# A change to a kernel

A Trainium2 kernel in Tile. Each change is traced through the code before it is run; then its result is given, and at the end why.

## The inputs

From the reference program:

~~~python
D_MODEL = 1024
BATCH = 1
SEQ = 1024
DEPTH = 1
GRID_W = 64
CTX_LEN = 256
N_MIXERS = 2
CONV_WIDTH = 3
GLA_HEADS = 4
GLA_DK_TOT = D_MODEL // 2
GLA_DV_TOT = D_MODEL
GLA_DK = GLA_DK_TOT // GLA_HEADS
GLA_DV = GLA_DV_TOT // GLA_HEADS
GLA_GATE_RANK = 16
GLA_TAU = 16.0
GLA_CHUNK = 64
D_FF = -(-8 * D_MODEL // (3 * 256)) * 256
N_ADA = 6
EPS = 1e-6
kernel_name = "hybrid_conv_gla_diffusion_trunk"
_drawn_inputs = setup_inputs
def setup_inputs(seed: int = 0) -> dict:
    key = jax.random.key(seed)
    ks = jax.random.split(key, 24)
    n_conv = (DEPTH + N_MIXERS - 1) // N_MIXERS
    n_gla = DEPTH // N_MIXERS
    nrm = lambda k, shape, s: jax.random.normal(k, shape, jnp.float32) * s
    d = D_MODEL
    return {
        "x": nrm(ks[0], (BATCH, SEQ, d), 1.0),
        "c": nrm(ks[1], (BATCH, d), 1.0),
        "ctx": nrm(ks[2], (BATCH, CTX_LEN, d), 1.0),
        "c_ctx": nrm(ks[3], (d,), 1.0),
        "ada_w": nrm(ks[4], (DEPTH, d, N_ADA * d), 0.5 * d ** -0.5),
        "ada_b": nrm(ks[5], (DEPTH, N_ADA * d), 0.01),
        "norm1_g": 1.0 + nrm(ks[6], (DEPTH, d), 0.02),
        "norm2_g": 1.0 + nrm(ks[7], (DEPTH, d), 0.02),
        "conv_w_in": nrm(ks[8], (n_conv, d, 3 * d), d ** -0.5),
        "conv_w": nrm(ks[9], (n_conv, CONV_WIDTH, d), CONV_WIDTH ** -0.5),
        "conv_w_out": nrm(ks[10], (n_conv, d, d), d ** -0.5),
        "gla_w_in": nrm(ks[11], (n_gla, d, 2 * GLA_DK_TOT + 2 * GLA_DV_TOT), d ** -0.5),
        "gla_b_r": nrm(ks[12], (n_gla, GLA_DV_TOT), 0.01),
        "gla_w_a1": nrm(ks[13], (n_gla, 2, d, GLA_GATE_RANK), d ** -0.5),
        "gla_w_a2": nrm(ks[14], (n_gla, 2, GLA_GATE_RANK, GLA_DK_TOT), GLA_GATE_RANK ** -0.5),
        "gla_b_a": nrm(ks[15], (n_gla, 2, GLA_DK_TOT), 0.01),
        "gla_norm_g": 1.0 + nrm(ks[16], (n_gla, GLA_DV), 0.02),
        "gla_w_out": nrm(ks[17], (n_gla, GLA_DV_TOT, d), GLA_DV_TOT ** -0.5),
        "ffn_w_in": nrm(ks[18], (DEPTH, d, 2 * D_FF), d ** -0.5),
        "ffn_w_out": nrm(ks[19], (DEPTH, D_FF, d), D_FF ** -0.5),
        "final_g": 1.0 + nrm(ks[20], (d,), 0.02),
    }
def setup_inputs(seed=0):
    import zlib
    import numpy as np
    out = dict(_drawn_inputs(seed))
    spreads = {}
    factors = {'ada_b': 3.418, 'norm1_g': 4.455, 'norm2_g': 34.029, 'final_g': 8.688}
    for name, (base, spread) in spreads.items():
        noise = np.random.default_rng([zlib.crc32(name.encode()), seed]).standard_normal(out[name].shape)
        drawn = base * np.exp(spread * noise) if base else spread * noise
        out[name] = __import__('jax').numpy.asarray(drawn.astype(out[name].dtype))
    for name, factor in factors.items():
        out[name] = (out[name] * factor).astype(out[name].dtype)
    return out
~~~

## The kernel

This version passes the check below.

~~~python
import itertools
from contextlib import ExitStack, nullcontext
import concourse.bass as bass
import concourse.tile as tile
from concourse import mybir
from concourse.masks import make_identity
from concourse._compat import with_exitstack
F32 = mybir.dt.float32
F32R = mybir.dt.float32r
AF = mybir.ActivationFunctionType
ALU = mybir.AluOpType
ENG = mybir.EngineType
P = 128
H = 512
GRID_W = 64
EPS = 1e-6
TERMS = ((0, 0), (0, 1), (1, 0))
@with_exitstack
def trunk_kernel(ctx: ExitStack, tc: tile.TileContext, x, c, ada_w, ada_b, norm1_g, norm2_g,
                 conv_w_in, conv_w, conv_w_out, ffn_w_in, ffn_w_out, final_g, out):
    nc = tc.nc
    x, out = x[0], out[0]
    T, D = x.shape
    KD = D // P
    KH = KD // 2
    NT = T // P
    TH = H // P
    FF = ffn_w_out.shape[1]
    NF = FF // P
    FH = NF // 2
    ada_w = ada_w[0]
    conv_w_in, conv_w_out, conv_w = conv_w_in[0], conv_w_out[0], conv_w[0]
    ffn_w_in, ffn_w_out = ffn_w_in[0], ffn_w_out[0]
    cst = ctx.enter_context(tc.tile_pool(name="cst", bufs=1))
    sb = ctx.enter_context(tc.tile_pool(name="sb", bufs=1))
    dram = ctx.enter_context(tc.tile_pool(name="dram", bufs=1, space=bass.MemoryType.DRAM))
    psp = ctx.enter_context(tc.tile_pool(name="psp", bufs=8, space=bass.MemoryType.PSUM))
    def f(ap):
        return ap.bitcast(F32)
    def t_s(name, shape, dt=F32):
        return sb.tile(shape, dt, name=name, tag="s", bufs=32)
    def t_sr(name, shape):
        return t_s(name, shape, F32R)
    def t_wop(name, shape):
        return sb.tile(shape, F32R, name=name, tag="wop", bufs=8)
    def t_wraw(name, shape):
        return sb.tile(shape, F32, name=name, tag="wraw", bufs=5)
    def t4(name, shape=None):
        return sb.tile(shape or [P, D], F32, name=name, tag="t4", bufs=3)
    def t2(name, shape=None):
        return sb.tile(shape or [P, H], F32, name=name, tag="t2", bufs=6)
    def tiny(name):
        return sb.tile([P, 1], F32, name=name, tag="tiny", bufs=8)
    def bank(name):
        return psp.tile([P, H], F32, name=name, tag="ps")
    def sub(o, a, b):
        return nc.vector.tensor_tensor(o, a, b, op=ALU.subtract)
    def add(o, a, b):
        return nc.vector.tensor_tensor(o, a, b, op=ALU.add)
    def mul(o, a, b):
        return nc.vector.tensor_tensor(o, a, b, op=ALU.mult)
    def split(hi, lo, raw):
        nc.scalar.copy(hi, raw)
        sub(lo, raw, f(hi))
    def in_order(*engines):
        return tc.manual_schedule(engines=set(engines))
    ident = cst.tile([P, P], F32, name="ident")
    ones = cst.tile([P, 1], F32, name="ones")
    mhalf = cst.tile([P, 1], F32, name="mhalf")
    def rows_of(name, vectors):
        rows = t2(name)[:, :P]
        nc.vector.memset(rows, 0.0)
        for r, queue, v in vectors:
            v = v.rearrange("o (k p) -> (o k) p", p=P)
            queue.dma_start(rows[r:r + v.shape[0], :], v)
        return rows
    def columns_of(name, n, rows):
        ps = bank(f"{name}_ps")
        nc.tensor.transpose(ps[:, :P], rows, ident)
        cols = cst.tile([P, n], F32, name=name)
        nc.vector.tensor_copy(cols, ps[:, :n])
        return cols
    R_C, R_G1, R_AB, R_G2, R_CW = 0, KD, 2 * KD, 0, KD
    rows1 = rows_of("rows1", ((R_C, nc.scalar, c), (R_AB, nc.scalar, ada_b), (R_G1, nc.gpsimd, norm1_g)))
    make_identity(nc, ident)
    nc.gpsimd.memset(ones, 1.0)
    nc.gpsimd.memset(mhalf, -0.5)
    rows2 = rows_of("rows2", ((R_G2, nc.gpsimd, norm2_g), (R_CW, nc.gpsimd, conv_w)))
    nc.scalar.activation(rows1[:KD, :], rows1[:KD, :], AF.Silu)
    cols = columns_of("cols", 8 * KD, rows1)
    cs, g1c, ab = cols[:, R_C:R_C + KD], cols[:, R_G1:R_G1 + KD], cols[:, R_AB:]
    ab1 = cst.tile([P, 6 * KD], F32, name="ab1")
    nc.vector.tensor_scalar(ab1, ab, 1.0, None, op0=ALU.add)
    aw = ada_w.rearrange("(k p) (j d) -> p k j d", p=P, j=6)
    class Ada:
        def __init__(self, j0, nj, d0, w, tiles, accs=1):
            self.j0, self.d0, self.w = j0, d0, w
            self.name = f"ada{j0}_{d0}"
            self.acc = [t2(f"{self.name}_acc{i}", [P, nj, w]) for i in range(accs)]
            kk = D // (nj * w)
            self.rows = []
            for k0 in range(0, KD, kk):
                raw = next(tiles)(f"{self.name}_w{k0}", [P, kk, nj, w])
                for j in range(nj):
                    self.last_load = nc.sync.dma_start(raw[:, :, j, :], aw[:, k0:k0 + kk, j0 + j, d0:d0 + w]).ins
                self.rows += [raw[:, i] for i in range(kk)]
            self.done = 0
        def sums(self, n=KD):
            for k in range(self.done, min(self.done + n, KD)):
                acc, by = self.acc[k % len(self.acc)], cs[:, k:k + 1]
                if k < len(self.acc):
                    nc.vector.tensor_scalar(acc, self.rows[k], by, None, op0=ALU.mult)
                else:
                    nc.vector.scalar_tensor_tensor(acc, self.rows[k], by, acc, op0=ALU.mult, op1=ALU.add)
                self.done = k + 1
        def total(self):
            self.ps = []
            for i in range(self.w // P):
                ps = bank(f"{self.name}_ps{i}")
                for j in range(2):
                    for n, acc in enumerate(self.acc):
                        nc.tensor.matmul(ps[:, j:j + 1], lhsT=acc[:, j, i * P:(i + 1) * P], rhs=ones,
                                         start=n == 0, stop=n == len(self.acc) - 1)
                self.ps.append(ps)
        def columns(self, i, g, scale, shift):
            ps, k, j0 = self.ps[i], self.d0 // P + i, self.j0
            nc.vector.tensor_scalar(scale[:, k:k + 1], ps[:, 1:2], ab1[:, (j0 + 1) * KD + k:(j0 + 1) * KD + k + 1],
                                    g[:, k:k + 1], op0=ALU.add, op1=ALU.mult)
            nc.vector.tensor_scalar(shift[:, k:k + 1], ps[:, 0:1], ab[:, j0 * KD + k:j0 * KD + k + 1], None, op0=ALU.add)
        def row(self, to):
            ps = bank(f"{self.name}_ps")
            nc.tensor.matmul(ps[0:1, :], lhsT=ones, rhs=self.acc[0][:, 0, :], start=True, stop=True)
            b = t2(f"{self.name}_b")
            nc.gpsimd.dma_start(b[0:1, :], ada_b[0:1, self.j0 * D + self.d0:self.j0 * D + self.d0 + self.w])
            add(b[0:1, :], ps[0:1, :], b[0:1, :])
            nc.gpsimd.dma_start(to[:, self.d0:self.d0 + self.w], b[0:1, :])
    scale1, shift1, scale2, shift2 = [cst.tile([P, KD], F32, name=n) for n in ("scale1", "shift1", "scale2", "shift2")]
    def rstd_of(sums, name):
        ms = tiny(f"{name}_ms")
        nc.gpsimd.tensor_scalar(ms, sums, 1.0 / D, EPS, op0=ALU.mult, op1=ALU.add)
        r = tiny(f"{name}_r")
        nc.gpsimd.tensor_tensor(r, ms, mhalf, op=ALU.pow)
        return r
    QUARTER = {(0, 0): "11", (0, 1): "12", (1, 0): "21", (1, 1): "22"}
    A = {}
    def a_tiles(name, kp):
        A[name, kp] = [t_sr(f"A{name}{s}{kp}", [P, 2, H]) for s in "hl"]
        return A[name, kp]
    def operand(name, kp, raw):
        split(*a_tiles(name, kp), raw)
    xT = [[t_s(f"xT{h}_{kp}", [P, 2, H]) for kp in range(KH)] for h in range(2)]
    class Tokens:
        def __init__(self, t):
            self.t, self.h, self.i, self.ps = t, t // TH, t % TH, {}
            self.x = t_s(f"x{t}", [P, D])
            nc.sync.dma_start(self.x, x[t * P:(t + 1) * P, :])
        def squares(self):
            self.ss = tiny(f"x{self.t}_ss")
            nc.scalar.activation(xT[1][self.i].rearrange("p k t -> p (k t)"), self.x, AF.Square, accum_out=self.ss)
        def rstd(self):
            self.r = rstd_of(self.ss, f"x{self.t}")
        def scale(self):
            if self.h == 0 or self.i > 1:
                nc.vector.tensor_scalar(self.x, self.x, self.r, None, op0=ALU.mult)
            else:
                nc.scalar.mul(self.x, self.x, self.r)
        def transposes(self, g):
            self.ps[g] = bank(f"xT{self.t}_{g}")
            for i in range(4):
                k = 4 * g + i
                nc.tensor.transpose(self.ps[g][:, i * P:(i + 1) * P], self.x[:, k * P:(k + 1) * P], ident)
        def copies(self, g, vector=(False, False)):
            for kp, vector in zip((2 * g, 2 * g + 1), vector):
                o = xT[self.h][kp][:, :, self.i * P:(self.i + 1) * P]
                src = self.ps[g][:, (kp % 2) * 2 * P:(kp % 2 + 1) * 2 * P].rearrange("p (k t) -> p k t", k=2)
                if vector:
                    nc.vector.tensor_copy(o, src)
                else:
                    nc.scalar.copy(o, src)
    def h_of(k, h):
        hi, lo = A[QUARTER[h, k // KH], k % KH // 2]
        return hi[:, k % 2, :], lo[:, k % 2, :]
    def modulate1(k, h):
        o = xT[h][k // 2][:, k % 2, :]
        nc.scalar.activation(o, o, AF.Identity, scale=scale1[:, k:k + 1], bias=shift1[:, k:k + 1])
        nc.scalar.copy(h_of(k, h)[0], o)
    def low1(k, h):
        hi, lo = h_of(k, h)
        sub(lo, xT[h][k // 2][:, k % 2, :], f(hi))
    C0 = 2
    JS = (2, 1, 0)
    for h in range(1):
        for kp in range(2):
            a_tiles("11", kp), a_tiles("12", kp)
    w0, w0raw, ps0 = [None] * KD, [None] * KD, {}
    def load0(k):
        w0raw[k] = t_wraw(f"w0r_{k}", [P, 3, C0 * P])
        nc.sync.dma_start(w0raw[k], conv_w_in[k * P:(k + 1) * P, :].rearrange("p (j n) -> p j n", j=3)[:, :, :C0 * P])
    def high0(k):
        w0[k] = [(t_sr if k % 2 else t_wop)(f"w0{s}_{k}", [P, 3, C0 * P]) for s in "hl"]
        nc.scalar.copy(w0[k][0], w0raw[k])
    def low0(k):
        sub(w0[k][1], w0raw[k], f(w0[k][0]))
    def term0(k, h, cts=range(C0)):
        for ct in cts:
            for j in JS:
                if k == 0:
                    ps0[ct, j, h] = bank(f"u{ct}_{j}_{h}")
                for i, (wi, hi) in enumerate(TERMS):
                    mm = nc.tensor.matmul(ps0[ct, j, h], lhsT=w0[k][wi][:, j, ct * P:(ct + 1) * P], rhs=h_of(k, h)[hi],
                                          start=(k == 0 and i == 0), stop=(k == KD - 1 and i == 2))
        return mm.ins
    vd = dram.tile([KD, P, T], F32, name="vd")
    def convolve(ct, u, cv):
        cw = [cwc[:, t * KD + ct:t * KD + ct + 1] for t in range(3)]
        nc.scalar.mul(cv, u, cw[1])
        u3 = u.rearrange("p (r w) -> p r w", w=GRID_W)
        cv3 = cv.rearrange("p (r w) -> p r w", w=GRID_W)
        nc.vector.scalar_tensor_tensor(cv3[:, :, 1:], u3[:, :, :-1], cw[0], cv3[:, :, 1:], op0=ALU.mult, op1=ALU.add)
        nc.vector.scalar_tensor_tensor(cv3[:, :, :-1], u3[:, :, 1:], cw[2], cv3[:, :, :-1], op0=ALU.mult, op1=ALU.add)
    first = {}
    def gated0(ct, h):
        u = first[ct, h] = t2(f"u{ct}_{h}")
        nc.scalar.copy(u, ps0[ct, 2, h])
        mul(u, ps0[ct, 1, h], u)
    def mixed0(ct, h):
        cv = t2(f"cv{ct}_{h}")
        convolve(ct, first[ct, h], cv)
        mul(cv, ps0[ct, 0, h], cv)
        nc.gpsimd.dma_start(vd[ct, :, h * H:(h + 1) * H], cv)
    class Pair:
        PLAN = {"P1": ("X", "11"), "P6": ("X", "S2"), "P7": ("X", "S3"), "P4": ("X", "22"), "P2": ("Y", "12"),
                "P5": ("Z", "S1"), "P3": ("Z", "S4")}
        def __init__(self, name, columns, tile=t_wop):
            self.name, self.w, self.banks, self.raw, self.done = name, {}, {}, [], []
            for j, src in enumerate(columns):
                raw = t_wraw(f"wr_{name}_{j}", [P, KD, P])
                self.last_load = nc.sync.dma_start(raw, src.rearrange("(k p) n -> p k n", p=P)).ins
                self.raw.append(raw)
            self.weight("P1", self.raw[0][:, :KH, :], tile)
            self.weight("P2", self.raw[0][:, KH:, :], tile)
        def weight(self, pname, raw, tile=t_wop):
            w = self.w[pname] = tile(f"B{pname}_{self.name}", [P, 2, KH, P])
            split(w[:, 0], w[:, 1], raw)
        def weights(self, tile=t_wop):
            (b11, b21), (b12, b22) = [(raw[:, :KH, :], raw[:, KH:, :]) for raw in self.raw]
            sub(b11, b12, b11)
            self.weight("P5", b11, tile)
            self.weight("P3", b22)
            sub(b12, b22, b12)
            sub(b22, b22, b11)
            self.weight("P6", b22, tile)
            self.weight("P7", b12, tile)
            sub(b21, b21, b22)
            self.weight("P4", b21, tile)
        def products(self, *names):
            for name in names:
                into, aname = self.PLAN[name]
                first = into not in self.banks
                if first:
                    self.banks[into] = bank(f"{into}_{self.name}")
                ps, w = self.banks[into], self.w[name]
                for kp in range(2):
                    for kk in range(2):
                        for i, (wi, hi) in enumerate(TERMS):
                            mm = nc.tensor.matmul(ps, lhsT=w[:, wi, 2 * kp + kk, :], rhs=A[aname, kp][hi][:, kk, :],
                                                  start=(first and kp == 0 and kk == 0 and i == 0),
                                                  stop=(kp == 1 and kk == 1 and i == 2),
                                                  skip_group_check=not first)
                self.last_mm = mm.ins
                self.done.append(name)
                self.after(name, ps)
        def after(self, name, ps):
            if name == "P1":
                self.e = t4(f"e_{self.name}")
                self.p1, self.u2 = self.e[:, :H], self.e[:, H:]
                nc.scalar.copy(self.p1, ps)
            elif name == "P6":
                nc.scalar.copy(self.u2, ps)
            elif name == "P7":
                self.u3 = t2(f"u3_{self.name}")
                nc.scalar.copy(self.u3, ps)
                if "Z" in self.banks:
                    self.c22(self.banks["Z"], self.u3)
            elif name == "P5" and "P7" in self.done:
                self.c22(ps, self.u3)
            elif name == "P2":
                self.c11(ps, self.p1)
            elif name == "P4":
                self.c21(ps)
            elif name == "P3":
                self.c12(ps, self.u2)
                self.finish()
        def finish(self):
            pass
    def in_turn(pairs, count, between=None):
        prev, pairs = None, itertools.islice(pairs, count)
        for p in itertools.chain(pairs, [None]):
            started = p is not None and "X" in p.banks
            if p is not None:
                if started and "P6" not in p.w:
                    p.weights()
                p.products("P6" if started else "P1")
            if prev is not None:
                prev.products("P4", "P3")
                if between:
                    between(prev)
            if p is not None:
                count -= 1
                if "P6" not in p.w:
                    p.weights()
                for name in ("P2", "P6", "P5", "P7") if count else ("P6", "P2", "P7", "P5"):
                    if name not in p.done:
                        p.products(name)
            prev = p
    class Mix(Pair):
        def __init__(self, ct, j, prev):
            self.ct, self.j, self.prev = ct, j, prev
            self.o = prev.o if prev else {}
            super().__init__(f"m{ct}_{j}", [conv_w_in[:, j * D + (ct + i) * P:j * D + (ct + i + 1) * P] for i in range(2)],
                             t_sr if ct == C0 and j > 0 else t_wop)
        def to(self, i, h):
            if self.j == 2 and i not in self.o:
                self.o[i] = t_s(f"u{self.ct + i}", [P, 2, H])
            return self.o[i][:, h, :]
        def c11(self, ps, p1):
            if self.j == 2:
                add(self.to(0, 0), ps, p1)
            else:
                add(p1, ps, p1)
                mul(self.to(0, 0), self.to(0, 0), p1)
        def c21(self, ps):
            if self.j == 2:
                nc.scalar.copy(self.to(0, 1), ps)
            else:
                mul(self.to(0, 1), ps, self.to(0, 1))
        def c22(self, ps, u3):
            if self.j == 2:
                add(self.to(1, 1), ps, u3)
            else:
                add(u3, ps, u3)
                mul(self.to(1, 1), self.to(1, 1), u3)
        def c12(self, ps, u2):
            if self.j == 2:
                add(self.to(1, 0), ps, u2)
            else:
                add(u2, ps, u2)
                mul(self.to(1, 0), self.to(1, 0), u2)
        def finish(self):
            if self.j == 1:
                for i in range(2):
                    cv = t_s(f"cv{self.ct + i}", [P, 2, H])
                    convolve(self.ct + i, self.o[i].rearrange("p h t -> p (h t)"), cv.rearrange("p h t -> p (h t)"))
                    self.o[i] = cv
            elif self.j == 0:
                for i in range(2):
                    nc.gpsimd.dma_start(vd[self.ct + i].rearrange("p (h t) -> p h t", h=2), self.o[i])
    def operands(raw):
        s1 = [t_wraw(f"S1_{kp}", [P, 2, H]) for kp in range(2)]
        for kp in range(2):
            add(s1[kp], raw[1][kp], raw[1][kp + 2])
            operand("S1", kp, s1[kp])
        yield
        for kp in range(2):
            sub(s1[kp], s1[kp], raw[0][kp])
            operand("S2", kp, s1[kp])
        yield
        for kp in range(2):
            sub(raw[1][kp], raw[0][kp], raw[1][kp])
            operand("S3", kp, raw[1][kp])
        yield
        for kp in range(2):
            sub(raw[0][kp + 2], raw[0][kp + 2], s1[kp])
            operand("S4", kp, raw[0][kp + 2])
        yield
    def mixes():
        for ct in range(C0, KD, 2):
            p = None
            for j in JS:
                p = Mix(ct, j, p)
                yield p
    with in_order(ENG.SP, ENG.DVE, ENG.Activation, ENG.PE):
        xs = [Tokens(t) for t in range(TH)]
        spans = [(0, 1, (t_s, t_s)), (1, 1, (t_s, t_s)), (2, 2, (t4, t4, t4, t_wraw)), (4, 2, (t_s,) * 4),
                 (6, 2, (t4, t4, t4, t_wraw))]
        def piece():
            k, n, tiles = spans.pop(0)
            p = Ada(0, 2, k * P, n * P, iter(tiles), 2)
            p.ks = range(k, k + n)
            for kk in p.ks:
                load0(kk)
            return p
        def columns(p):
            if KD - 1 in p.ks:
                high0(KD - 1)
            for i, k in enumerate(p.ks):
                p.columns(i, g1c, scale1, shift1)
                modulate1(k, 0)
                if KD - 1 not in p.ks:
                    high0(k + 1)
        p, r = piece(), piece()
        for i in range(TH):
            xs[i].squares()
            xs[i].rstd()
        for i in range(TH):
            if i == TH - 1:
                p.sums(3)
            xs[i].scale()
            for g in range(2):
                xs[i].transposes(g)
                if i < TH - 1:
                    xs[i].copies(g)
        p.sums()
        high0(0)
        for g in range(2):
            xs[-1].copies(g)
        low0(0)
        p.total()
        columns(p)
        while r:
            then = piece() if spans else None
            n = KD // len(p.ks)
            for k in p.ks:
                r.sums(n)
                low1(k, 0)
                low0(k + 1)
                if k == p.ks[-1]:
                    r.total()
                term0(k, 0)
            if not then:
                xs = [Tokens(TH + i) for i in range(TH)]
                for i in range(TH):
                    xs[i].squares()
                    xs[i].rstd()
            columns(r)
            p, r = r, then
        for i in range(TH):
            xs[i].scale()
        low0(KD - 1)
        low1(KD - 2, 0)
        low1(KD - 1, 0)
        mix = mixes()
        def transposed(i):
            for g in range(2):
                xs[i].transposes(g)
                xs[i].copies(g, (False, True))
        cols2 = columns_of("cols2", 4 * KD, rows2)
        g2c, cwc = cols2[:, R_G2:R_G2 + KD], cols2[:, R_CW:]
        term0(KD - 2, 0)
        transposed(0), transposed(1)
        two = [next(mix) for _ in range(2)]
        term0(KD - 1, 0)
        gated0(0, 0)
        transposed(2), transposed(3)
        mixed0(0, 0)
        two[0].products("P1")
        gated0(1, 0)
        two[1].products("P1")
        mixed0(1, 0)
        for m in two:
            m.products("P2")
    for kp in range(2):
        a_tiles("21", kp), a_tiles("22", kp)
    for k in range(KD):
        modulate1(k, 1)
        low1(k, 1)
        term0(k, 1)
    ops = operands(xT)
    next(ops)
    for ct in range(C0):
        gated0(ct, 1)
        mixed0(ct, 1)
    for _ in ops:
        pass
    g_rows = [dram.tile([1, D], F32, name=f"g{n}_row") for n in (1, 2)]
    pieces = [(2, 1, 0, H), (2, 1, H, H)] + [(3, 2, d0, 2 * P) for d0 in range(0, D, 2 * P)]
    pending = []
    small = itertools.cycle([t_wraw])
    def finish_piece(p=None):
        a = pending.pop(0)
        with tc.issue_after(p.last_mm) if p else nullcontext():
            if a.j0 == 3:
                a.total()
                for i in range(len(a.ps)):
                    a.columns(i, g2c, scale2, shift2)
            else:
                a.row(g_rows[a.j0 == 5])
    def start_piece(p):
        with tc.issue_after(p.last_load):
            a = Ada(*pieces.pop(0), small)
        a.sums()
        pending.append(a)
    def between_mixes(p):
        if pending and p.j == 2:
            finish_piece(p)
        if pending and p.j == 0:
            finish_piece(p)
        if pieces and p.j != 1:
            start_piece(p)
    in_turn(itertools.chain(two, mix), 9, between_mixes)
    wo = []
    for k in range(KD):
        raw = t_wraw(f"wor_{k}", [P, D])
        nc.sync.dma_start(raw, conv_w_out[k * P:(k + 1) * P, :])
        wo.append([t_sr(f"wo{s}_{k}", [P, D]) for s in "hl"])
        split(*wo[k], raw)
    g1 = t_wraw("g1", [P, D])
    nc.gpsimd.dma_start(g1, g_rows[0].broadcast_to([P, D]))
    x1d = dram.tile([T, D], F32, name="x1d")
    h2 = [[None] * KH, [None] * KH]
    def h2_of(t, xn):
        h, ts = t // TH, slice((t % TH) * P, (t % TH + 1) * P)
        for g in range(2):
            ps2 = bank(f"x1T{t}_{g}")
            for i in range(4):
                k = 4 * g + i
                nc.tensor.transpose(ps2[:, i * P:(i + 1) * P], xn[:, k * P:(k + 1) * P], ident)
            for i in range(4):
                k = 4 * g + i
                if t % TH == 0 and k % 2 == 0:
                    h2[h][k // 2] = t_s(f"h2_{k}_{h}", [P, 2, H])
                o, src = h2[h][k // 2][:, k % 2, ts], ps2[:, i * P:(i + 1) * P]
                if i % 2:
                    nc.scalar.activation(o, src, AF.Identity, scale=scale2[:, k:k + 1], bias=shift2[:, k:k + 1])
                else:
                    nc.vector.tensor_scalar(o, src, scale2[:, k:k + 1], shift2[:, k:k + 1], op0=ALU.mult, op1=ALU.add)
    def v_tile(t, parts):
        hi, lo = [t_wop(f"v{s}_t{t}", [P, KD, P]) for s in "hl"]
        for a, b in parts:
            nc.sync.dma_start(f(lo[:, a:b, :]), vd[a:b, :, t * P:(t + 1) * P].rearrange("k p t -> p k t"))
            split(hi[:, a:b, :], lo[:, a:b, :], f(lo[:, a:b, :]))
        return hi, lo
    ys, vt, xr = {}, {}, {}
    def y_steps(t, ks, at=None, then=None):
        if t not in ys:
            ys[t] = [bank(f"y{t}_{n}") for n in range(2)]
        for k in ks:
            for n in range(2):
                for i, (vi, wi) in enumerate(TERMS):
                    mm = nc.tensor.matmul(ys[t][n], lhsT=vt[t][vi][:, k, :], rhs=wo[k][wi][:, n * H:(n + 1) * H],
                                          start=(k == 0 and i == 0), stop=(k == KD - 1 and i == 2))
            if k == at:
                with tc.issue_after(mm.ins):
                    then()
    def residual(t):
        xt = t4(f"xr{t}")
        nc.sync.dma_start(xt, x[t * P:(t + 1) * P, :])
        x1 = t4(f"x1_{t}")
        last = t == NT - 1
        ss = [tiny(f"x1_{t}_ss{n}") for n in range(1 + last)]
        for n in range(2):
            ns = slice(n * H, (n + 1) * H)
            mul(x1[:, ns], ys[t][n], g1[:, ns])
            add(x1[:, ns], x1[:, ns], xt[:, ns])
            if last:
                nc.scalar.activation(xt[:, ns], x1[:, ns], AF.Square, accum_out=ss[n])
        if last:
            add(ss[0], ss[0], ss[1])
        else:
            nc.scalar.activation(xt, x1, AF.Square, accum_out=ss[0])
        nc.gpsimd.dma_start(x1d[t * P:(t + 1) * P, :], x1)
        r = rstd_of(ss[0], f"x1_{t}")
        if last:
            nc.vector.tensor_scalar(xt[:, :H], x1[:, :H], r, None, op0=ALU.mult)
            nc.scalar.mul(xt[:, H:], x1[:, H:], r)
        else:
            nc.scalar.mul(xt, x1, r)
        xr[t] = xt
    K0 = KD - 2
    for t in range(2):
        vt[t] = v_tile(t, ((0, K0), (K0, KD)))
        y_steps(t, range(K0))
    while pending:
        finish_piece()
    for t in range(2):
        vt[t + 2] = v_tile(t + 2, ((0, KD),))
        y_steps(t, range(K0, KD))
        residual(t)
    for t in range(2, NT):
        if t + 2 < NT:
            vt[t + 2] = v_tile(t + 2, ((0, KD),))
        def then():
            h2_of(t - 1 if t > 2 else 0, xr[t - 1 if t > 2 else 0])
        y_steps(t, range(KD), 6 if t == 3 else 4, then)
        if t == 2:
            h2_of(1, xr[1])
        residual(t)
        if t == TH + 1:
            for kp in range(2):
                operand("11", kp, h2[0][kp])
    for kp in range(2):
        operand("12", kp, h2[0][kp + 2])
    class Gate(Pair):
        def __init__(self, ft):
            self.ft = ft
            super().__init__(f"f{ft}", [ffn_w_in[:, j * FF + ft * P:j * FF + (ft + 1) * P] for j in range(2)])
        def c11(self, ps, p1):
            self.sa = t2(f"sa_{self.ft}")
            add(self.sa, ps, p1)
            nc.scalar.activation(self.sa, self.sa, AF.Silu)
        def c21(self, ps):
            self.sc = t2(f"sc_{self.ft}")
            nc.scalar.activation(self.sc, ps, AF.Silu)
        def c22(self, ps, u3):
            add(u3, ps, u3)
        def c12(self, ps, u2):
            add(u2, ps, u2)
        def finish(self):
            at = self.at = t_s(f"a_{self.ft}", [P, 2, H])
            mul(at[:, 1, :], self.u3, self.sc)
            mul(at[:, 0, :], self.u2, self.sa)
    ad = {n: dram.tile([FH, P, H], F32, name=f"ad_{n}") for n in ("11", "12", "22", "S1", "S2", "S3", "S4")}
    acts = {}
    sums_left = []
    def spill(p):
        i = p.ft % FH
        acts[p.ft] = p.at
        if p.ft < FH:
            nc.gpsimd.dma_start(ad["11"][i], p.at[:, 0, :])
            return
        nc.gpsimd.dma_start(ad["12"][i], p.at[:, 0, :])
        nc.gpsimd.dma_start(ad["22"][i], p.at[:, 1, :])
        if i == FH - 1:
            sums_left.append(i)
        else:
            spill_sums(i)
    def spill_sums(i):
        a, at = acts.pop(i), acts.pop(i + FH)
        sx, sy = t_s(f"asx_{i}", [P, 2, H]), t_s(f"asy_{i}", [P, 2, H])
        add(sx[:, 0, :], a[:, 1, :], at[:, 1, :])
        sub(sx[:, 1, :], sx[:, 0, :], a[:, 0, :])
        sub(sy[:, 0, :], a[:, 0, :], a[:, 1, :])
        sub(sy[:, 1, :], at[:, 0, :], sx[:, 1, :])
        nc.gpsimd.dma_start(ad["S1"][i], sx[:, 0, :])
        nc.gpsimd.dma_start(ad["S2"][i], sx[:, 1, :])
        nc.gpsimd.dma_start(ad["S3"][i], sy[:, 0, :])
        nc.gpsimd.dma_start(ad["S4"][i], sy[:, 1, :])
    order = [ft for i in range(FH) for ft in (i, i + FH)]
    two = [Gate(ft) for ft in order[:2]]
    for p in two:
        p.weights(t_sr)
    three = two + [Gate(order[2])]
    three[2].weights()
    for p in two:
        p.products("P1")
    h2_of(NT - 1, xr[NT - 1])
    three[2].products("P1")
    for p in three:
        p.products("P2")
    ops = operands(h2)
    next(ops)
    for p in three:
        p.products("P5")
    next(ops)
    for p in two:
        p.products("P6")
    next(ops)
    for p in two:
        p.products("P7")
    for kp in range(2):
        operand("22", kp, h2[1][kp + 2])
    for p in two:
        p.products("P4")
    next(ops)
    for p in two:
        p.products("P3")
        spill(p)
    pieces += [(5, 1, 0, H), (5, 1, H, H)]
    def between_gates(p):
        spill(p)
        if pending:
            finish_piece(p)
        elif pieces:
            start_piece(p)
    in_turn(itertools.chain(three[2:], map(Gate, order[3:])), NF - 2, between_gates)
    queued = []
    def load(o, src):
        with tc.issue_after(queued[-1]) if queued else nullcontext():
            queued.append(nc.sync.dma_start(o, src).ins)
    ksteps = [(k, min(2, FH - k)) for k in range(0, FH, 2)]
    wq = {"11": (0, 0), "12": (0, 1), "21": (1, 0), "22": (1, 1)}
    tchain = {}
    def wsource(pname, k, n):
        def part(name, where=t_wraw):
            o = where(f"w3_{pname}_{name}_{k}", [P, 2, H])
            kh, nh = wq[name]
            r0 = (kh * FH + k) * P
            load(o[:, :n], ffn_w_out[r0:r0 + n * P, nh * H:(nh + 1) * H].rearrange("(k p) n -> p k n", p=P))
            return o[:, :n]
        if pname == "P1":
            return part("11")
        if pname == "P2":
            o = part("21")
            sub(tchain[k], o, tchain[k])
            return o
        if pname == "P3":
            return part("22")
        if pname == "P5":
            tchain[k] = part("12", t_s)
            sub(tchain[k], tchain[k], part("11"))
        elif pname == "P6":
            sub(tchain[k], part("22"), tchain[k])
        elif pname == "P7":
            o = part("22")
            sub(o, o, part("12"))
            return o
        return tchain[k]
    top, bot = [None] * TH, [None] * TH
    L, R = slice(0, H), slice(H, D)
    def x1_part(t, name, cols, tile):
        x1 = tile(f"{name}{t}", [P, cols.stop - cols.start])
        load(x1, x1d[t * P:(t + 1) * P, cols])
        return x1
    def residual_part(t, z, to, x1, cols):
        mul(to, z, g2[:, cols])
        add(to, to, x1)
        i = 2 * t + (cols is R)
        nc.scalar.activation(x1, to, AF.Square, accum_out=parts[:, i:i + 1])
    parts = cst.tile([P, 2 * NT], F32, name="parts")
    x1b = [None] * TH
    def top_left(t):
        zl = top[t][:, L]
        residual_part(t, zl, zl, x1_part(t, "x1l", L, t2), L)
        mul(zl, zl, fg[:, L])
    def rstd_sum(t):
        s = tiny(f"z{t}_ss")
        add(s, parts[:, 2 * t:2 * t + 1], parts[:, 2 * t + 1:2 * t + 2])
        return rstd_of(s, f"z{t}")
    def epilogue(pname, t, z):
        if pname == "P1":
            top[t] = t_s(f"top{t}", [P, D])
            nc.scalar.copy(top[t][:, L], z)
        elif pname == "P5":
            bot[t] = t_s(f"bot{t}", [P, D])
            nc.scalar.copy(bot[t][:, R], z)
        elif pname == "P6":
            nc.scalar.copy(top[t][:, R], z)
        elif pname == "P2":
            add(top[t][:, L], z, top[t][:, L])
            add(top[t][:, R], top[t][:, R], bot[t][:, R])
            if t < 2:
                top_left(t)
        elif pname == "P7":
            nc.scalar.copy(bot[t][:, L], z)
            x1 = x1b[t] = x1_part(t + TH, "x1", slice(0, D), t_s)
            zr = bot[t][:, R]
            add(zr, bot[t][:, L], zr)
            residual_part(t + TH, zr, zr, x1[:, R], R)
            mul(zr, zr, fg[:, R])
            if t >= 2:
                top_left(t)
        elif pname == "P3":
            zr = top[t][:, R]
            add(zr, z, zr)
            residual_part(t, zr, zr, x1_part(t, "x1r", R, t2), R)
            r = rstd_sum(t)
            nc.vector.scalar_tensor_tensor(zr, zr, r, fg[:, R], op0=ALU.mult, op1=ALU.mult)
            nc.scalar.mul(top[t][:, L], top[t][:, L], r)
            nc.gpsimd.dma_start(out[t * P:(t + 1) * P, :], top[t])
        else:
            zl, rows = bot[t][:, L], out[(t + TH) * P:(t + TH + 1) * P]
            residual_part(t + TH, z, zl, x1b[t][:, L], L)
            r = rstd_sum(t + TH)
            nc.vector.scalar_tensor_tensor(zl, zl, r, fg[:, L], op0=ALU.mult, op1=ALU.mult)
            nc.scalar.mul(bot[t][:, R], bot[t][:, R], r)
            nc.sync.dma_start(rows[:, L], zl)
            nc.scalar.dma_start(rows[:, R], bot[t][:, R])
    zx = [None] * TH
    done = None
    for pname, aname in (("P1", "11"), ("P5", "S1"), ("P6", "S2"), ("P2", "12"), ("P7", "S3"), ("P3", "S4"), ("P4", "22")):
        into_x = pname in ("P1", "P6", "P7", "P4")
        fresh = pname == "P1" or not into_x
        zs = zx if into_x else [None] * TH
        if fresh:
            zs[:] = [bank(f"z{pname}_{t}") for t in range(TH)]
        ops = []
        final = pname == "P4"
        def weights3(k, n):
            wr = wsource(pname, k, n)
            wt = t_sr if final and k >= 8 else t_wop
            w = [wt(f"w3{s}_{pname}_{k}", [P, 2, H])[:, :n] for s in "hl"]
            nc.scalar.copy(w[0], wr)
            return w, wr
        def tokens3(k, n):
            hi, lo = [t_sr(f"a3{s}_{pname}_{k}", [P, 2, H])[:, :n] for s in "hl"]
            load(f(lo), ad[aname][k:k + n].rearrange("k p t -> p k t"))
            nc.scalar.copy(hi, f(lo))
            return (hi, lo), f(lo)
        def low3(k):
            for (hi, lo), raw in ops[k // 2]:
                sub(lo, raw, f(hi))
        def steps(t, k):
            (a, _), (w, _) = ops[k // 2]
            for i, (ai, wi) in enumerate(TERMS):
                mm = nc.tensor.matmul(zs[t], lhsT=a[ai][:, k % 2, t * P:(t + 1) * P], rhs=w[wi][:, k % 2, :],
                                      start=(fresh and k == 0 and i == 0), stop=(k == FH - 1 and i == 2),
                                      skip_group_check=not fresh)
            return mm.ins
        early = {k: weights3(k, n) for k, n in ksteps[:2]} if pname == "P1" else {}
        group = TH - 1 if final else TH
        for k, n in ksteps:
            ops.append((tokens3(k, n), early.get(k) or weights3(k, n)))
            if k >= 2:
                low3(k - 2)
                while sums_left:
                    spill_sums(sums_left.pop())
                for kk in range(k - 2, k):
                    for t in range(group):
                        steps(t, kk)
                if done and k // 2 - 1 < TH:
                    epilogue(done[0], k // 2 - 1, done[1][k // 2 - 1])
            if pname == "P6" and k == 4:
                g2, fg = t_s("g2", [P, D]), t_s("fg", [P, D])
                load(g2, g_rows[1].broadcast_to([P, D]))
                load(fg, final_g.rearrange("(o d) -> o d", o=1).broadcast_to([P, D]))
        low3(FH - 1)
        for t in range(group):
            mm = steps(t, FH - 1)
        if final:
            for t in range(group):
                epilogue(pname, t, zs[t])
            with tc.issue_after(mm):
                for k in range(FH):
                    steps(TH - 1, k)
            epilogue(pname, TH - 1, zs[TH - 1])
        done = (pname, zs)
_INS = ["x", "c", "ada_w", "ada_b", "norm1_g", "norm2_g", "conv_w_in", "conv_w", "conv_w_out",
        "ffn_w_in", "ffn_w_out", "final_g"]
_OUTS = [((1, 1024, 1024), "float32")]
def kernel(**inputs):
    import numpy as _np
    import concourse.bacc as _bacc
    import concourse.tile as _tile
    from concourse import mybir as _mybir
    from concourse.bass_utils import run_bass_kernel_spmd as _run
    nc = _bacc.Bacc("TRN2", target_bir_lowering=False, num_devices=1)
    arrays, args = {}, []
    for name in _INS:
        a = _np.ascontiguousarray(inputs[name])
        arrays[f"in_{name}_dram"] = a
        args.append(nc.dram_tensor(f"in_{name}_dram", a.shape, _mybir.dt.from_np(a.dtype), kind="ExternalInput").ap())
    for i, (shape, dtype) in enumerate(_OUTS):
        dt = _mybir.dt.from_np(_np.dtype(dtype))
        args.append(nc.dram_tensor(f"out_{i}_dram", shape, dt, kind="ExternalOutput").ap())
    with _tile.TileContext(nc) as tc:
        trunk_kernel(tc, *args)
    r = _run(nc, [arrays], core_ids=[0])
    got = tuple(r.results[0][f"out_{i}_dram"] for i in range(len(_OUTS)))
    return got[0]
~~~

## The check

Each version is built for the chip and then run in the instruction-level simulator with its race detector on. The run must end, and the outputs must be finite and agree with the reference within bounds. A version can fail by a data race, a semaphore race, a deadlock, NaN or inf, wrong values, a read of memory that it has not written, or a refusal by the build. The simulator fills memory that was never written with NaN and refuses most reads of bytes that still belong to an earlier tile. Tile gives a tile its slot at its first write; tiles of one tag take their slots in the order in which the code first writes them, while other ready work may be reordered; a deadlock over slots is found when the kernel is built.

## Change 1, to the kernel above

~~~diff
--- before.py
+++ after.py
@@ -594,6 +594,10 @@
         def __init__(self, ft):
             self.ft = ft
             super().__init__(f"f{ft}", [ffn_w_in[:, j * FF + ft * P:j * FF + (ft + 1) * P] for j in range(2)])
+        def weights(self, tile=t_wop):
+            super().weights(tile)
+            if self.ft == order[-1]:
+                start_output()
         def c11(self, ps, p1):
             self.sa = t2(f"sa_{self.ft}")
             add(self.sa, ps, p1)
@@ -672,7 +676,6 @@
             finish_piece(p)
         elif pieces:
             start_piece(p)
-    in_turn(itertools.chain(three[2:], map(Gate, order[3:])), NF - 2, between_gates)
     queued = []
     def load(o, src):
         with tc.issue_after(queued[-1]) if queued else nullcontext():
@@ -705,6 +708,28 @@
             sub(o, o, part("12"))
             return o
         return tchain[k]
+    PRODUCTS = {"P1": "11", "P5": "S1", "P6": "S2", "P2": "12", "P7": "S3", "P3": "S4", "P4": "22"}
+    def weights3(pname, k, n):
+        wr = wsource(pname, k, n)
+        wt = t_sr if pname == "P4" and k >= 8 else t_wop
+        hi, lo = [wt(f"w3{s}_{pname}_{k}", [P, 2, H])[:, :n] for s in "hl"]
+        nc.scalar.copy(hi, wr)
+        return hi, lo, wr
+    def tokens3(pname, k, n):
+        hi, lo = [t_sr(f"a3{s}_{pname}_{k}", [P, 2, H])[:, :n] for s in "hl"]
+        load(f(lo), ad[PRODUCTS[pname]][k:k + n].rearrange("k p t -> p k t"))
+        nc.scalar.copy(hi, f(lo))
+        return hi, lo, f(lo)
+    def low3(hi, lo, raw):
+        sub(lo, raw, f(hi))
+    early = {}
+    def start_output():
+        for k, n in ksteps[:2]:
+            early[k] = tokens3("P1", k, n), weights3("P1", k, n)
+            if k == 0:
+                for operand3 in early[k]:
+                    low3(*operand3)
+    in_turn(itertools.chain(three[2:], map(Gate, order[3:])), NF - 2, between_gates)
     top, bot = [None] * TH, [None] * TH
     L, R = slice(0, H), slice(H, D)
     def x1_part(t, name, cols, tile):
@@ -760,14 +785,20 @@
         else:
             zl, rows = bot[t][:, L], out[(t + TH) * P:(t + TH + 1) * P]
             residual_part(t + TH, z, zl, x1b[t][:, L], L)
+            if t == TH - 1:
+                zf = t2("zf")
+                mul(zf, zl, fg[:, L])
             r = rstd_sum(t + TH)
-            nc.vector.scalar_tensor_tensor(zl, zl, r, fg[:, L], op0=ALU.mult, op1=ALU.mult)
+            if t == TH - 1:
+                nc.vector.tensor_scalar(zl, zf, r, None, op0=ALU.mult)
+            else:
+                nc.vector.scalar_tensor_tensor(zl, zl, r, fg[:, L], op0=ALU.mult, op1=ALU.mult)
             nc.scalar.mul(bot[t][:, R], bot[t][:, R], r)
             nc.sync.dma_start(rows[:, L], zl)
             nc.scalar.dma_start(rows[:, R], bot[t][:, R])
     zx = [None] * TH
     done = None
-    for pname, aname in (("P1", "11"), ("P5", "S1"), ("P6", "S2"), ("P2", "12"), ("P7", "S3"), ("P3", "S4"), ("P4", "22")):
+    for pname in PRODUCTS:
         into_x = pname in ("P1", "P6", "P7", "P4")
         fresh = pname == "P1" or not into_x
         zs = zx if into_x else [None] * TH
@@ -775,33 +806,23 @@
             zs[:] = [bank(f"z{pname}_{t}") for t in range(TH)]
         ops = []
         final = pname == "P4"
-        def weights3(k, n):
-            wr = wsource(pname, k, n)
-            wt = t_sr if final and k >= 8 else t_wop
-            w = [wt(f"w3{s}_{pname}_{k}", [P, 2, H])[:, :n] for s in "hl"]
-            nc.scalar.copy(w[0], wr)
-            return w, wr
-        def tokens3(k, n):
-            hi, lo = [t_sr(f"a3{s}_{pname}_{k}", [P, 2, H])[:, :n] for s in "hl"]
-            load(f(lo), ad[aname][k:k + n].rearrange("k p t -> p k t"))
-            nc.scalar.copy(hi, f(lo))
-            return (hi, lo), f(lo)
-        def low3(k):
-            for (hi, lo), raw in ops[k // 2]:
-                sub(lo, raw, f(hi))
+        def low(k):
+            for operand3 in ops[k // 2]:
+                low3(*operand3)
         def steps(t, k):
-            (a, _), (w, _) = ops[k // 2]
+            a, w = ops[k // 2]
             for i, (ai, wi) in enumerate(TERMS):
                 mm = nc.tensor.matmul(zs[t], lhsT=a[ai][:, k % 2, t * P:(t + 1) * P], rhs=w[wi][:, k % 2, :],
                                       start=(fresh and k == 0 and i == 0), stop=(k == FH - 1 and i == 2),
                                       skip_group_check=not fresh)
             return mm.ins
-        early = {k: weights3(k, n) for k, n in ksteps[:2]} if pname == "P1" else {}
         group = TH - 1 if final else TH
         for k, n in ksteps:
-            ops.append((tokens3(k, n), early.get(k) or weights3(k, n)))
+            now = early.pop(k, None)
+            ops.append(now or (tokens3(pname, k, n), weights3(pname, k, n)))
             if k >= 2:
-                low3(k - 2)
+                if k > 2 or pname != "P1":
+                    low(k - 2)
                 while sums_left:
                     spill_sums(sums_left.pop())
                 for kk in range(k - 2, k):
@@ -813,7 +834,7 @@
                 g2, fg = t_s("g2", [P, D]), t_s("fg", [P, D])
                 load(g2, g_rows[1].broadcast_to([P, D]))
                 load(fg, final_g.rearrange("(o d) -> o d", o=1).broadcast_to([P, D]))
-        low3(FH - 1)
+        low(FH - 1)
         for t in range(group):
             mm = steps(t, FH - 1)
         if final:
~~~

### Trace

1. The diff, in order.
 - `Gate.weights`: calls `super().weights(tile)`, then `start_output()` for `order[-1]`.
 - The last `in_turn(...)` moves below `queued`, `load`, `ksteps`, `wsource` and the new helpers.
 - New `PRODUCTS`, `weights3`, `tokens3`, `low3`, `early`, `start_output`: tags `s`, `wop`, `wraw`; DRAM `ad["11"]`; SP loads.
 - `epilogue` P4: for `t == TH - 1` a new `zf` (tag `t2`), a multiply, and a `tensor_scalar`.
 - Output loop: iterates `PRODUCTS`; `low(k)` replaces `low3(k)`; `early.pop`; the low step at k=2 of P1 is skipped.

2. Sizes. D_FF = 11*256 = 2816, so NF = 22 and FH = 11. `ksteps` = (0,2),(2,2),(4,2),(6,2),(8,2),(10,1). `order` = 0,11,1,12,...,10,21, so `order[-1]` is 21.

3. Is `start_output` called exactly once, with its names bound? The first gates call `p.weights(t_sr)` and `three[2].weights()`; their `ft` values are 0, 11 and 1, and `order` is already assigned. `in_turn` gets 1 + 19 = 20 pairs against `NF - 2` = 20, so gate 21 is the last. Its X bank is absent at entry, so P1 runs first. Gate 10 then runs P4 and P3 and is spilled, and `if "P6" not in p.w: p.weights()` runs once for gate 21. `queued`, `load`, `tchain`, `wq` and `early` all stand above the moved call. Names are bound.

4. Who writes the DRAM bytes? `tokens3("P1", 0, 2)` reads `ad["11"][0:2]` and the second reads `[2:4]`. `spill` writes `ad["11"][i]` for ft 0 to 3, all traced long before gate 21. DMA queues do not order this read after the write by themselves, but the DRAM tile belongs to a pool, so the read after write is tracked. Nothing later writes `ad["11"]`; gate 21 writes `"12"` and `"22"`.

5. Tag `s`, 32 slots. Seven operands (11, 12, S1, S2, S3, 22, S4) hold 4 tiles each = 28. For pair 9 there are `at` of 9 and 20 plus `asx_9`, `asy_9`: 32. These four go when their spill DMAs end, which wait on nothing later. At `start_output` the live tiles are 28 + `at` of gate 10 = 29, and operand 11 has its last reader in gate 21's P1, already traced earlier: 25 once that is done. The four early token tiles make 29. Could `at` of gate 21, first written after them, be a link of a cycle? The token tiles need only DRAM data and slots from gate 10's side or P1; none needs gate 21's finish. `at` of 21 makes 30, and by then its P2 to P7 have released operands. `asx_10` and `asy_10` come after all 28 are releasable. No cycle in this tag.

6. Tag `wop`, 8 slots. Gate 21 writes P1, P2, P5, P3, P6, P7, P4 = 7. P1's product is traced before, so its slot comes free. `w3h_P1_0` and `w3l_P1_0` then fill 8. `w3h_P1_2` is the ninth live tile: it waits for a release, and the next products are P6, P2, P7, P5. Does P6 need that ACT copy? P6 reads `w["P6"]`, split before `start_output`, and A S2; its bank X exists; its follow-up is `nc.scalar.copy(self.u2, ps)` into `e`, allocated at P1. Should that follow-up be queued behind the waiting ACT copy, the copy waits only for the P6 matmuls, not for the follow-up. P2, P7 and P5 write Y, X and Z. P7 rewrites X after `u2` is copied, so P7 could sit behind the ACT copy, but the P6 release suffices for the copy. `w3l_P1_2` is first written by `low(2)` at k=4, after `w3h_P1_4`; by then gate 21's weights are releasable by P4 and P3, which depend on none of these tiles.

7. The DVE side of the same point. `low3` for k=0 waits for two loads and two ACT copies. Those copies come before the k=2 copy in code and need slots counted free: the seven gate tiles minus P1 leave two. Thus even DVE work behind it, such as `c11`, follows without a ring.

8. Tag `wraw`, 5 slots. Gate 21 holds 2 until `weights` has split them; earlier gates' raws are finished. `w3_P1_11_0` and `w3_P1_11_2` take 2, for 4. The k=2 one lives until `low(2)`, and k=4 adds another. It fits. The gpsimd piece (j0=5) is started and finished in the first few gates, so it is absent here.

9. SP ordering. The first `load` has no edge; each later one is put after `queued[-1]`. No Gate constructor follows `start_output`, so weight loads are not behind the chain. Within a step the order is now tokens then weights, with no dependency reversed.

10. The loop by hand, P1. k=0: `early.pop(0)` gives a tuple, appended; nothing else. k=2: popped; `k > 2 or pname != "P1"` is false, and operand 0's lows were already subtracted in `start_output`, so `steps` at 0 and 1 read written lows. k=4: fresh tokens and weights; `low(2)` runs on `ops[1]`, then steps 2 and 3. Last: k=10 runs `low(8)`; afterwards `low(10)` takes `ops[5]`, with n=1, and `steps(t, 10)` reads index 0. For P5 onwards `early` is empty and k=2 does run `low(0)`. No low is doubled or missed; a doubled low on tokens would matter since raw aliases lo.

11. Shapes of entries: `ops` holds `(hi, lo, raw)` pairs; `a, w = ops[k // 2]` and `a[ai]` with ai in {0,1} picks hi or lo. `low3(*operand3)` matches three arguments. `weights3` keeps `t_sr` for P4 with k>=8. `PRODUCTS` keeps the sequence P1, P5, P6, P2, P7, P3, P4 and the pairings with 11, S1, S2, 12, S3, S4, 22.

12. PSUM: z banks are first written in `steps`, which stay after gate 21's P3. `start_output` opens no bank, and start flags are unchanged.

13. `zf`: `t2` has 6 slots; `x1l` and `x1r` tiles have ended readers by then, and the sole reader of `zf` follows it. `mul(zf, zl, fg[:, L])` reads `zl` written by `residual_part`; `tensor_scalar(zl, zf, r, None, mult)` gives zl*fg*r, the same product up to rounding. The ACT Square reads old `zl`, and `r` depends on that Square's sum, so the overwrite comes after it. Operands are F32 in SBUF with a [P,1] scalar, which the Trainium skill gives as a legal scalar operand read per partition.

14. Weighing. No fault was met. The riskiest new access is the ninth `wop` tile `w3h_P1_2`, written while gate 21's weights are live; it is closed by `("P6", "P2", "P7", "P5")`, whose first product needs nothing of it. Second is the skipped low step, closed by `if k == 0:` in `start_output`. The forecast is that the version passes.

Verdict before the run: it passes the check (chance of passing: 88 in 100).

### Result

The version passed the check.

## Why change 1 passed

A near version read memory that it had not written, or went out of bounds:

~~~text
RuntimeError: Attempt to read data for psum tensor zP1_0_6218 (id: 176) accessed memory that's potentially conflicting with
  - X_f20_5768 (line 55, id: 167)
~~~

From that version to this one:

~~~diff
--- before.py
+++ after.py
@@ -786,6 +786,12 @@
             zl, rows = bot[t][:, L], out[(t + TH) * P:(t + TH + 1) * P]
             residual_part(t + TH, z, zl, x1b[t][:, L], L)
+            if t == TH - 1:
+                zf = t2("zf")
+                mul(zf, zl, fg[:, L])
             r = rstd_sum(t + TH)
-            nc.vector.scalar_tensor_tensor(zl, zl, r, fg[:, L], op0=ALU.mult, op1=ALU.mult)
+            if t == TH - 1:
+                nc.vector.tensor_scalar(zl, zf, r, None, op0=ALU.mult)
+            else:
+                nc.vector.scalar_tensor_tensor(zl, zl, r, fg[:, L], op0=ALU.mult, op1=ALU.mult)
             nc.scalar.mul(bot[t][:, R], bot[t][:, R], r)
             nc.sync.dma_start(rows[:, L], zl)
@@ -815,6 +821,7 @@
             now = early.pop(k, None)
             ops.append(now or (tokens3(pname, k, n), weights3(pname, k, n)))
-            if k > 2 or k == 2 and pname != "P1":
-                low(k - 2)
+            if k >= 2:
+                if k > 2 or pname != "P1":
+                    low(k - 2)
                 while sums_left:
                     spill_sums(sums_left.pop())
~~~

The delicate place is the k=2 trip of P1. `start_output` has already subtracted the lows for k=0, so that trip must skip `low(0)`: on the tokens `raw` is `f(lo)`, and a second subtraction would spoil them. It must still run everything else. The outer `if k >= 2:` keeps `steps(t, 0)` and `steps(t, 1)`, and only `low(k - 2)` stands under `if k > 2 or pname != "P1":`.

The near version had one guard, `if k > 2 or k == 2 and pname != "P1":`, over the whole body. In P1 at k=2 it skipped both steps, and with them, for each `zP1_` bank, the only matmul for which `start=(fresh and k == 0 and i == 0)` is true. The first matmul into `zP1_0` was then at k=2 without start. It accumulated onto a bank whose contents were still `X_f20`'s, which is the pair the message names. The other `zP1_` banks would likely meet the same fault (not run).

The deciding rule comes from the message, that an accumulating matmul reads its bank. It also comes from the Trainium skill's PSUM page: without `first_mm` a matmul adds wherever the has-written bit is set. The differing `zf` lines play no part.

On a chip. No chip run of this version is shown, and a pass in the simulator leaves that open.

The trace in hindsight. The forecast was right. Step 10 decided it: it runs P1's k=2 trip, finds the low skipped and keeps "`steps` at 0 and 1", which is what the near version lost. It never quotes `if k >= 2:`, the line that keeps them. Step 12 says "start flags are unchanged" without adding that the k=0 matmul must be issued for its flag to exist. Step 14 puts the `wop` wait first instead.

No step's conclusion is false, but step 8 misdescribes one detail: it names a single gpsimd piece with j0=5, while the code has two, `(5, 1, 0, H), (5, 1, H, H)`, and fills their `wraw` tiles by `nc.sync.dma_start`. Both are finished within four calls of `between_gates`, so its slot count stands. Recounted: 20 gates in the last `in_turn`, 28 operand tiles in `s`, and six live gate weights plus two `w3` tiles filling eight `wop` slots. The pass settles the slot-cycle doubts of steps 5 to 8 for the build.

To carry over. When part of a loop's first working trip is moved ahead of the loop, check that the guard skips only the moved part, and that the matmul carrying `start` for each PSUM bank is still issued.
